# A change to a kernel

A Trainium2 kernel in raw Bass. Each change is traced through the code before it is run; then its result is given, and at the end why.

## The inputs

From the reference program:

~~~python
D_MODEL = 1024
BATCH = 1
SEQ = 256
DEPTH = 1
DEC_BATCH = 8
DEC_SEQ = 1
PAST_LEN = 2048
PAGE_SIZE = 128
A_HEADS = 8
HEAD_DIM = 64
A_WIDTH = A_HEADS * HEAD_DIM
PATTERNS = ((128, 1), (512, 4), (2048, 16))
MAX_WINDOW = 2048
BLOCK = 128
NUM_BUCKETS = 32
MAX_DISTANCE = 2048
SCALE = HEAD_DIM ** -0.5
NEG = -1e30
R_HEADS = 8
R_HEAD = 64
R_WIDTH = R_HEADS * R_HEAD
DECAY_LORA = 64
AAA_LORA = 64
GATE_LORA = 128
GN_EPS = 64e-5
N_RWKV_COLS = 3 * R_WIDTH + DECAY_LORA + AAA_LORA + GATE_LORA
N_IN_COLS = 3 * A_WIDTH + N_RWKV_COLS + 2 * D_MODEL
N_EXPERTS = 32
TOP_K = 4
D_EXPERT = D_MODEL
SWIGLU_LIMIT = 7.0
SWIGLU_ALPHA = 1.702
MOE_BLOCK = 128
RMS_EPS = 1e-6
kernel_name = 'dilated_rwkv7_moe_hybrid_step'
_drawn_inputs = setup_inputs
def setup_inputs(seed: int = 0) -> dict:
    key = jax.random.key(seed)
    ks = iter(jax.random.split(key, 40))
    nrm = lambda shape, scale: jax.random.normal(next(ks), shape, jnp.float32) * scale
    wbuf = min(MAX_WINDOW, PAST_LEN)
    L = DEPTH
    return {
        'x_prompt': nrm((BATCH, SEQ, D_MODEL), 1.0),
        'x_sample': nrm((DEC_BATCH, DEC_SEQ, D_MODEL), 1.0),
        'cache_k': nrm((L, DEC_BATCH, wbuf, A_HEADS, HEAD_DIM), 1.0),
        'cache_v': nrm((L, DEC_BATCH, wbuf, A_HEADS, HEAD_DIM), 1.0),
        'state_wkv': nrm((L, DEC_BATCH, R_HEADS, R_HEAD, R_HEAD), 0.3),
        'state_shift': nrm((L, DEC_BATCH, N_RWKV_COLS), 1.0),
        'rel_bias': nrm((NUM_BUCKETS, A_HEADS), 0.3),
        'ln1': 1.0 + nrm((L, D_MODEL), 0.01),
        'w_in': nrm((L, D_MODEL, N_IN_COLS), D_MODEL ** -0.5),
        'rwkv_mu': jax.random.uniform(next(ks), (L, N_RWKV_COLS), jnp.float32),
        'w0': jax.random.uniform(next(ks), (L, R_WIDTH), jnp.float32, -4.0, 1.0),
        'w_decay_up': nrm((L, DECAY_LORA, R_WIDTH), 0.5 * DECAY_LORA ** -0.5),
        'a0': nrm((L, R_WIDTH), 0.1),
        'w_a_up': nrm((L, AAA_LORA, R_WIDTH), AAA_LORA ** -0.5),
        'w_g_up': nrm((L, GATE_LORA, R_WIDTH), GATE_LORA ** -0.5),
        'k_k': 0.85 + nrm((L, R_WIDTH), 0.05),
        'k_a': 1.0 + nrm((L, R_WIDTH), 0.05),
        'r_k': nrm((L, R_HEADS, R_HEAD), 0.1),
        'gn_w': 1.0 + nrm((L, R_WIDTH), 0.01),
        'gn_b': nrm((L, R_WIDTH), 0.01),
        'w_branch_a': nrm((L, A_WIDTH, D_MODEL), A_WIDTH ** -0.5),
        'w_branch_b': nrm((L, R_WIDTH, D_MODEL), R_WIDTH ** -0.5),
        'w_out': nrm((L, D_MODEL, D_MODEL), D_MODEL ** -0.5),
        'ln2': 1.0 + nrm((L, D_MODEL), 0.01),
        'w_router': nrm((L, D_MODEL, N_EXPERTS), D_MODEL ** -0.5),
        'b_router': nrm((L, N_EXPERTS), 0.01),
        'w_gate_up': nrm((L, N_EXPERTS, D_MODEL, 2 * D_EXPERT), D_MODEL ** -0.5),
        'b_gate_up': nrm((L, N_EXPERTS, 2 * D_EXPERT), 0.01),
        'w_down': nrm((L, N_EXPERTS, D_EXPERT, D_MODEL), D_EXPERT ** -0.5),
        'b_down': nrm((L, N_EXPERTS, D_MODEL), 0.01),
        'ln_f': 1.0 + nrm((D_MODEL,), 0.01),
    }
def setup_inputs(seed=0):
    import zlib
    import numpy as np
    out = dict(_drawn_inputs(seed))
    spreads = {}
    factors = {'ln1': 2.77,
     'gn_w': 21.521,
     'gn_b': 36.812,
     'b_gate_up': 23.156,
     'b_down': 64.0,
     'ln_f': 166.049,
     'ln2': 4.089,
     'b_router': 4.273}
    for name, (base, spread) in spreads.items():
        noise = np.random.default_rng([zlib.crc32(name.encode()), seed]).standard_normal(out[name].shape)
        drawn = base * np.exp(spread * noise) if base else spread * noise
        out[name] = __import__('jax').numpy.asarray(drawn.astype(out[name].dtype))
    for name, factor in factors.items():
        out[name] = (out[name] * factor).astype(out[name].dtype)
    return out
~~~

## The kernel

This version passes the check below. Parts that the changes do not touch are left out, as marked.

~~~python
import concourse.bass as bass
from concourse import mybir
from contextlib import ExitStack
import numpy as np
F32 = mybir.dt.float32
I32 = mybir.dt.int32
ALU = mybir.AluOpType
ACT = mybir.ActivationFunctionType
AX = mybir.AxisListType
D = 1024
S = 256
NB = 8
T = S + NB
ROWS = [128, 128, NB]
NM = len(ROWS)
KD = D // 128
H = 8
E64 = 64
PAST = 2048
CA, CR, CG = 12, 14, 16
# ... lines 21 to 23 left out
SCALE = E64 ** -0.5
DECAY = float(np.exp(-0.5))
CH = 32
NCH = S // CH
NE = 32
FE = 1024
SLOT = 64
# ... lines 31 to 35 left out
KT = [128, 96, 97]
KO = [0, 128, 224]
NKEY = 321
P_LN1, P_MU, P_W0, P_A0, P_KK, P_KA, P_RK, P_GW, P_GB, P_N = 0, 8, 22, 26, 30, 34, 38, 42, 46, 50
CONST_NAMES = ["ident", "ones", "head_sum", "head_mean", "lo8", "up8", "up16", "up32", "strict", "incl",
               "neg_incl", "before", "slots", "idstack", "quad"]
def shape_constants():
# ... lines 43 to 45 left out
    m = {
        "ident": p == c, "ones": p >= 0 * c, "head_sum": same(64), "head_mean": same(64) / 64.0,
# ... lines 48 to 61 left out
    dist_s = np.concatenate([128 - np.arange(128), 512 - 4 * np.arange(96), 2048 - 16 * np.arange(96), [0]])
    out = []
    for dist, rows in ((dist_p, H), (dist_s, NB * H)):
        hot = (np.arange(32)[:, None] == bucket(np.maximum(dist, 0))[None, :]).astype(np.float32)
        n = count(dist)
        log = np.where(n > 0, np.log(np.maximum(n, 1).astype(np.float32)), np.float32(NEG)).astype(np.float32)
        out += [hot, np.ascontiguousarray(np.broadcast_to(log, (rows, len(dist))))]
    return {"c_mats": mats, "c_hot_p": out[0], "c_log_p": out[1], "c_hot_s": out[2], "c_log_s": out[3],
            "c_own": (np.arange(128)[:, None] % 32 == np.arange(512)[None, :] // 64).astype(np.float32)}
def psum_jobs():
    jobs = ["par", "ssT"] + [f"hT{m}{g}" for m in range(NM) for g in range(2)]
# ... lines 73 to 85 stand in the diff
              "MT", "AV", "HG", "Y0", "Rp"):
        jobs += [f"{k}{m}{par}" for m, par in grp]
    jobs += [f"TZ{c}" for c in range(NCH)]
    jobs += [x for c in range(1, NCH) for x in (f"st{c}", f"ma{c - 1}")] + ["ma7"]
    jobs += [f"yt{c}" for c in range(1, NCH)] + ["wkv", "sy"]
    jobs += [f"mu{c}" for c in range(4)] + [f"va{c}" for c in range(4)]
    jobs += [f"mb{d}" for d in range(KD)]
    jobs += ["wo2", "wo00", "wo01", "ht20", "ht21", "wo10", "wo11", "ro2", "ht00", "ht01", "ro0", "ht10", "ht11", "ro1"]
    jobs += ["rk", "gT"] + [f"bd{m}{g}" for m in range(NM) for g in range(2)]
    return jobs
FIXED_BANK = {"gT": 2, "bd00": 3, "bd01": 4, "bd10": 5, "bd11": 6, "bd20": 7, "bd21": 2}
# ... lines 97 to 102 left out
def build(nc, A, O):
    jobs = psum_jobs()
    assert len(set(jobs)) == len(jobs)
    bank = {j: FIXED_BANK.get(j, n % 8) for n, j in enumerate(jobs)}
    turn = {}
    for j in jobs:
        turn[j] = 1 + sum(bank[i] == bank[j] for i in turn)
    with ExitStack() as ctx:
        def sb(name, n, dt=F32, parts=128):
            return ctx.enter_context(nc.sbuf_tensor(name, [parts, n], dt))
        def sem(name):
            return ctx.enter_context(nc.semaphore(name))
        RING = sb("ring", 24576)
        WORK = sb("work", 28600)
        PS = [ctx.enter_context(nc.psum_tensor(f"ps{b}", [128, 512], F32)) for b in range(8)]
        def view(base, off, *dims):
            n = int(np.prod(dims))
            v = base[:, off:off + n]
            if len(dims) > 1:
                names = "abcd"[:len(dims)]
                v = v.rearrange("p (" + " ".join(names) + ") -> p " + " ".join(names),
                                **{k: d for k, d in zip(names[1:], dims[1:])})
            return v
        def bc(ap, at, n):
            ap = ap.unsqueeze(at)
            shape = list(ap.shape)
            shape[at] = n
            return ap.broadcast_to(shape)
        mats = view(WORK, 0, len(CONST_NAMES), 128)
        C = {n: mats[:, i, :] for i, n in enumerate(CONST_NAMES)}
# ... lines 133 to 139 left out
        parT = small(P_N)
# ... lines 141 to 147 left out
        relb = small(H)
        relb64 = small(NB, H)
        sqs = small(4, NB)
        svT = small(6, 4, NB)
        negm = small(H, 2)
        lsum = small(H, 2)
        rinv = small(H, 2)
        nms = small(1)
        lss = small(1)
        ris = small(1)
# ... lines 158 to 160 left out
        qkvT = view(WORK, 2792, CA, T)
# ... lines 162 to 165 left out
        oaT = view(WORK, 19688, 4, T)
        wlora = view(WORK, 19688, 2, 512)
        e = [view(WORK, 20744 + 1024 * i, 4, S) for i in range(6)]
# ... lines 169 to 173 left out
        bT = view(WORK, 10184 + 2112, 4, T)
        scanX = view(WORK, 20744 + 4096, 4 * NCH, 2 * CH)
        Y0 = view(WORK, 17576, 4, S)
        Rp = view(WORK, 17576 + 1024, 4, S)
        svn = view(WORK, 17048, 5, 512)
        svn5 = view(WORK, 13352, 512)
        S1 = view(WORK, 2792, 16, E64)
        S1t = view(WORK, 2792 + 1024, 16, E64)
        svec = view(WORK, 2792 + 2048, 6, E64)
        u1 = view(WORK, 2792 + 2048 + 384, 16)
        mixT = view(WORK, 17576, KD, T)
        WIN = [view(RING, 6144 * i, KD, GC * 128) for i in range(2)]
        vn = view(RING, 0, NM, 512)
# ... lines 187 to 193 stand in the diff
        PROD = [view(RING, 10240, 3, 512), view(RING, 23040, 3, 512)]
        Vb = [view(RING, 3072, 3, 512), view(RING, 4608, 3, 512), Kb[0], view(RING, 6144, 3, 512),
              view(RING, 7680, 3, 512), Kb[1], PROD[0], PROD[1]]
        B3 = view(RING, 12288, H, 384)
        shn = view(RING, 15360, RC)
        scanY = view(RING, 15360, 4 * NCH, 2 * CH)
        pts = view(RING, 15360, 3, NB, 32)
        pvm = view(RING, 15360 + 768, 2, 512)
# ... lines 202 to 207 stand in the diff
        ss = view(WORK, 20744, RC)
        hot_p = view(WORK, 20744 + 1792, NREL)
        log_p = view(WORK, 20744 + 1792 + 383, NREL)
        hot_s = view(WORK, 20744 + 1792 + 766, NKEY)
        log_s = view(WORK, 20744 + 1792 + 766 + 321, NKEY)
        arr = [view(RING, 2048 * i, 4, 4, 128) for i in range(10)]
        natV = view(RING, 20480, 2, 512)
        natK = view(RING, 20480 + 1024, 2, 512)
        natC = view(RING, 20480 + 2048, 2, 512)
        natB = view(RING, 20480 + 3072, 2, 512)
        aA, aAT, aL1T, aL2T, aBrk, aBrb, aAuk, aA2, aA2T, aI = arr
        HG = aA2
        AV = view(RING, 2048 * 2, 4, 4, 64)
        TT = view(RING, 0, NCH, 4, 128)
        Zc = view(RING, 2048 * 2, NCH, 4, 64)
        STd = view(RING, 2048 * 3, 4, 4, 128)
        STe = view(RING, 2048 * 9, 4, 4, 128)
        stc = [view(RING, 2048 * 6 + 256 * i, 4, 64) for i in range(NCH + 1)]
        del stc
        stc = [view(RING, 2048 * 6 + 256 * i, 4, 64) for i in range(NCH)]
        wkvn = view(WORK, 20744 + 3072, 4, 128)
        wa = view(RING, 2048 * 4, 4, D)
        wb = view(RING, 2048 * 7, 4, D)
        wo = view(RING, 0, KD, D)
# ... lines 232 to 234 left out
        UNIT = [view(RING, 2048 * u, 2048) for u in (6, 9, 10, 11, 4, 5, 7, 8, 0, 1, 2, 3)]
# ... lines 236 to 272 left out
        full = [sem(f"bank{b}_full") for b in range(8)]
        evac = [sem(f"bank{b}_evacuated") for b in range(8)]
        SEM = {}
        def S_(name):
            if name not in SEM:
                SEM[name] = sem(name)
            return SEM[name]
        def take(eng, job):
            eng.wait_ge(full[bank[job]], turn[job])
        def after(eng, *names):
            for job in names:
                eng.wait_ge(evac[bank[job]], turn[job])
        def psum(job, *dims, parts=128):
            return view(PS[bank[job]], 0, *dims)[:parts]
        class Chain:
            def __init__(self, eng, name):
                self.eng, self.sem, self.n = eng, S_(name), 0
            def __call__(self, ins):
                self.n += 1
                ins.then_inc(self.sem, 1)
                self.eng.wait_ge(self.sem, self.n)
            def free(self, ins, job):
                ins.then_inc(evac[bank[job]], 1)
                self.eng.wait_ge(evac[bank[job]], turn[job])
            def ready(self, ins, name, n=1):
                ins.then_inc(S_(name), 1)
                self.eng.wait_ge(S_(name), n)
# ... lines 300 to 305 left out
        def _(sp):
            def load(dst, src, name):
                sp.dma_start(dst, src).then_inc(S_(name), 16)
            def wait_pe(job):
                sp.wait_ge(full[bank[job]], turn[job])
# ... lines 311 to 354 left out
            for m in range(2):
                sp.dma_start(O["pk"][0, 0, m * 128:(m + 1) * 128].rearrange("s h d -> s (h d)"), kn[:, m, :]).then_inc(S_("st_out"), 16)
            sp.dma_start(O["sk"][0, :, 0].rearrange("b h d -> b (h d)"), kn[:NB, 2, :]).then_inc(S_("st_out"), 16)
# ... lines 358 to 365 left out
            for m in range(2):
                sp.dma_start(O["pv"][0, 0, m * 128:(m + 1) * 128].rearrange("s h d -> s (h d)"), vn[:, m, :]).then_inc(S_("st_out"), 16)
            sp.dma_start(O["sv"][0, :, 0].rearrange("b h d -> b (h d)"), vn[:NB, 2, :]).then_inc(S_("st_out"), 16)
# ... lines 369 to 373 left out
            for v in (6, 7):
                sp.wait_ge(S_("s_red"), v + 1)
# ... lines 376 to 401 left out
            def load_expert(ex, free):
                for k in range(KD):
                    free(k + 1)
                    sp.dma_start(UNIT[k], wgu[bass.ds(ex, 1), k * 128:(k + 1) * 128, :].rearrange("a p n -> p (a n)")).then_inc(S_(f"ld_u{k}"), 16)
                for u in range(4):
                    free(KD + u + 1)
# ... lines 408 to 425 left out
        def _(act):
            A_ = Chain(act, "act_step")
            def evacuate(job, dst, src, func=ACT.Copy, **kw):
                take(act, job)
                A_.free(nc.scalar.activation(dst, src, func, **kw), job)
            def root(sums, name):
                for m in range(NM):
                    n = ROWS[m]
                    A_.ready(nc.scalar.activation(rs1[:n, m:m + 1], sums[:n, m:m + 1], ACT.Sqrt, bias=eps[:n], scale=1.0 / D), name, m + 1)
            act.wait_ge(S_("eps"), 1)
            for m in range(NM):
                n = ROWS[m]
                act.wait_ge(S_(f"ld_x{m}"), 16)
                A_.ready(nc.scalar.activation(XS[:n, m, :], X[:n, m, :], ACT.Square, accum_out=sq1[:n, m:m + 1]),
                         "sumsq", m + 1)
            root(sq1, "rms1")
            evacuate("par", parT, psum("par", P_N))
            evacuate("ssT", ssT, psum("ssT", CR, NB))
            def project(*groups):
                for n in [g * GC + j for g in groups for j in range(GC)]:
                    job = f"pr{n}"
                    if n < CA:
                        evacuate(job, qkvT[:, n, :], psum(job, T))
                    elif n < CA + CR:
                        evacuate(job, rcT[:, n - CA, :], psum(job, T))
                    else:
                        evacuate(job, sgT[:, n - CA - CR, :], psum(job, T), ACT.Sigmoid)
            project(2, 3, 4, 0)
            act.wait_ge(S_("xr_ready"), 1)
            A_.ready(nc.scalar.activation(xr[0:64, 12, :], xr[0:64, 12, :], ACT.Tanh), "lora_in", 1)
            A_.ready(nc.scalar.activation(xr[:, 13, :], xr[:, 13, :], ACT.Sigmoid), "lora_in", 2)
            act.wait_ge(S_("scan_zero"), 1)
            for c in range(4):
                job = f"lw{c}"
                take(act, job)
                col = parT[:, P_W0 + c:P_W0 + c + 1]
                A_(nc.scalar.activation(sgs[:, c, :], psum(job, T)[:, S:T], ACT.Sigmoid, bias=col))
                dst = scanX[:, c * NCH:(c + 1) * NCH, CH:2 * CH]
                A_.free(nc.scalar.activation(dst, psum(job, T)[:, 0:S].rearrange("p (a b) -> p a b", b=CH),
                                             ACT.Sigmoid, bias=col), job)
            for c in range(4):
                evacuate(f"la{c}", aT[:, c, :], psum(f"la{c}", T), ACT.Sigmoid, bias=parT[:, P_A0 + c:P_A0 + c + 1])
            for c in range(4):
                evacuate(f"lg{c}", gT_[:, c, :], psum(f"lg{c}", T))
            project(1)
            act.wait_ge(S_("kk_max"), 1)
            A_.ready(nc.scalar.activation(bT, bT, ACT.Sqrt), "kk_norm", 1)
            act.wait_ge(S_("scan_done"), 1)
            cur = scanY[:, :, CH:2 * CH]
            prv = scanY[:, :, CH - 1:2 * CH - 1]
            r3 = lambda t: t.rearrange("p c (n b) -> p (c n) b", b=CH)
            A_.ready(nc.scalar.activation(r3(e[0]), cur, ACT.Exp, scale=-DECAY), "decays", 1)
            A_.ready(nc.scalar.activation(r3(e[1]), prv, ACT.Exp, scale=-DECAY), "decays", 2)
            A_.ready(nc.scalar.activation(r3(e[2]), cur, ACT.Exp, scale=DECAY), "decays", 3)
# ... lines 480 to 499 stand in the diff
                    v = ssb[:, h % 2, c0:c1]
                    ins = nc.scalar.activation(v, v, ACT.Exp, bias=negm[:, h, t:t + 1], accum_out=lsum[:, h, t:t + 1])
                    A_.ready(ins, "probs", 2 * h + t + 1)
# ... lines 503 to 515 stand in the diff
                evacuate(f"tK{m}", natK[:, m, :], psum(f"tK{m}", 512))
            for k, dst in (("A2T", aA2T), ("LX", aAT), ("LX2", aA2), ("AV", None), ("HG", None)):
                for g, (m, pr) in enumerate(GRP):
                    job = f"{k}{m}{pr}"
                    if k == "AV":
                        evacuate(job, AV[:, g], psum(job, 4, 64))
                    elif k == "HG":
                        evacuate(job, HG[:, g], psum(job, 4, 128))
                    else:
                        evacuate(job, dst[:, g], psum(job, 4, 128))
            act.wait_ge(S_("std_zero"), 2)
            for c in range(NCH - 1):
                after(act, f"st{c}") if c else act.wait_ge(S_("state"), 1)
                d = STd[:, c] if c < 4 else STe[:, c - 4]
                A_(nc.scalar.activation(d[0:64, :, 0:64], stc[c][0:64], ACT.Copy))
                A_.ready(nc.scalar.activation(d[64:128, :, 64:128], stc[c][64:128], ACT.Copy), "std", c + 1)
            evacuate("wkv", wkvn[:64], psum("wkv", 4, 128, parts=64))
            act.dma_start(O["pwkv"][0, 0].rearrange("(c a) v k -> v c a k", a=2),
                          wkvn[:64].rearrange("p c (a k) -> p c a k", a=2)).then_inc(S_("st_wkv"), 16)
            for c in range(4):
                after(act, f"mu{c}")
                A_.ready(nc.scalar.activation(e4w[:, c, :], YT[:, c, :], ACT.Square), "y_sq", c + 1)
            for c in range(4):
                evacuate(f"va{c}", e4w[:, c, :], psum(f"va{c}", T), ACT.Sqrt, bias=gn_eps)
            def rms2(i):
                m = MORDER[i]
                n = ROWS[m]
                after(act, "wo2" if m == 2 else f"wo{m}1")
                A_(nc.scalar.activation(h2[:n, m, :], acc[:n, m, :], ACT.Square, accum_out=sq1[:n, m:m + 1]))
                A_.ready(nc.scalar.activation(rs1[:n, m:m + 1], sq1[:n, m:m + 1], ACT.Sqrt, bias=eps[:n], scale=1.0 / D), "rms2", i + 1)
            def h2_T(m):
                for g in range(2):
                    evacuate(f"ht{m}{g}", h2T[:, 4 * g:4 * g + 4, m * 128:m * 128 + ROWS[m]], psum(f"ht{m}{g}", 4, ROWS[m]))
# ... lines 549 to 555 left out
            for i, m in enumerate(MORDER):
                n = ROWS[m]
                act.wait_ge(S_("sel_r"), i + 1)
                A_.ready(nc.scalar.activation(rexp[:n, m, :], lgt[:n, m, 0:NE], ACT.Exp, bias=ngm[:n, m:m + 1]), "r_exp", i + 1)
            def gathered(it):
                act.wait_ge(S_("xg_full"), it + 1)
                nc.scalar.activation(xg, PS[0][:, :], ACT.Copy).then_inc(S_("xg_out"), 1)
            def gathered_T(it):
                act.wait_ge(S_("xgT_full"), it + 1)
                nc.scalar.activation(xgT, PS[1][:, :].rearrange("p (c s) -> p c s", c=4), ACT.Copy).then_inc(S_("xgT_out"), 1)
            gathered(0)
            gathered_T(0)
            evacuate("gT", gateT[:NE], psum("gT", NM, 128, parts=NE))
            act.wait_ge(S_("moe_zero"), 1)
            act.wait_ge(S_("npass"), 1)
            nc.scalar.activation(lss[:1], lss[:1], ACT.Copy).then_inc(S_("y_out"), 1)
            act.wait_ge(S_("y_out"), 1)
            nc.scalar.activation(lss[:1], lss[:1], ACT.Copy).then_inc(S_("selgT_out"), 1)
            passes = act.value_load(npass[0:1, 0:1], min_val=1, max_val=PASSES)
            with act.Fori(0, passes) as p:
                with act.Fori(0, NE) as ex:
# ... lines 577 to 581 left out
                    nc.scalar.activation(selgT, PS[5][:, 0:384], ACT.Copy).then_inc(S_("selgT_out"), 1)
                    gathered_T(it + 1)
                    act.wait_ge(S_("actT_full"), it + 1)
                    nc.scalar.activation(actT, PS[4][:, :].rearrange("p (c s) -> p c s", c=4), ACT.Copy).then_inc(S_("actT_out"), 1)
                    act.wait_ge(S_("unit_used"), it * 12 + 24)
                    nc.scalar.activation(yS, PS[5][:, :], ACT.Copy).then_inc(S_("y_out"), 1)
            act.wait_ge(S_("acc_final"), 1)
            for m in range(NM):
                n = ROWS[m]
                A_.ready(nc.scalar.activation(h2[:n, m, :], acc[:n, m, :], ACT.Square, accum_out=sq1[:n, m:m + 1]), "sumsq3", m + 1)
# ... lines 592 to 599 left out
        def _(pool):
# ... lines 601 to 604 left out
            pool.dma_start(bvec_d, bc(bvec[:H], 1, 128)).then_inc(S_("st_bv"), 16)
            pool.wait_ge(S_("st_bv"), 16)
            pool.dma_start(B3[:, :, 128:384], bass.AP(bvec_d.tensor, 127, [[NREL - 1, 128], [128 * NREL, H], [1, 256]])).then_inc(S_("ld_B3"), 16)
            pool.dma_start(B3[:, :, 0:128], bass.AP(bvec_d.tensor, 255, [[NREL - 1, 128], [128 * NREL, H], [1, 128]])).then_inc(S_("ld_B3"), 16)
# ... lines 609 to 611 left out
            for b in range(NB):
                after(pool, f"qb{b}")
                pool.wait_ge(S_(f"ld_k{b % 2}"), 64 * (b // 2 + 1))
                if b >= 2:
                    pool.wait_ge(S_("s_red"), b - 1)
# ... lines 617 to 620 left out
            pool.wait_ge(full[bank["s7"]], turn["s7"])
# ... lines 622 to 653 left out
        def _(dve):
            V = Chain(dve, "dve_step")
            v = nc.vector
            def tt(out, a, b, op):
                return v.tensor_tensor(out, a, b, op)
# ... lines 659 to 668 left out
            for m in range(NM):
                n = ROWS[m]
                for g in range(2):
                    job = f"hT{m}{g}"
                    take(dve, job)
                    V.free(tt(hT[:, g * 4:(g + 1) * 4, m * 128:m * 128 + n], psum(job, 4, n),
                              parc(P_LN1 + 4 * g, 4, n), ALU.mult), job)
            V(v.memset(RING[96:128, 18432:21504], 0.0))
            V.ready(v.memset(mcount, 0.0), "kv_zero", 1)
            after(dve, "ssT", *[f"pr{CA + c}" for c in range(CR)])
            V(tt(xr[:, :, 1:S], rcT[:, :, 0:S - 1], rcT[:, :, 1:S], ALU.subtract))
            V(v.tensor_scalar(xr[:, :, 0:1], rcT[:, :, 0:1], -1.0, None, ALU.mult))
            V(tt(xr[:, :, S:T], ssT, rcT[:, :, S:T], ALU.subtract))
            V(tt(xr, xr, parc(P_MU, CR), ALU.mult))
            V.ready(tt(xr, xr, rcT, ALU.add), "xr_ready", 1)
            take(dve, "bvp")
            V.free(tt(bvec[:H], psum("bvp", NREL, parts=H), log_p[:H], ALU.add), "bvp")
            take(dve, "bvs")
            V.free(tt(biasS[:64], psum("bvs", NKEY, parts=64), log_s[:64], ALU.add), "bvs")
            V.ready(v.memset(mcount, 0.0), "bvec", 1)
            for g in range(4):
                job, n = f"sh{g}", (4 if g < 3 else 2) * 128
                take(dve, job)
                V.free(v.tensor_copy(shn[:9, g * 512:g * 512 + n], psum(job, n, parts=9)), job)
# ... lines 693 to 696 left out
            after(dve, *[f"lw{c}" for c in range(4)])
            src, dst = scanX, scanY
            for i, reach in enumerate((1, 2, 4, 8, 16)):
                ins = tt(dst[:, :, CH:2 * CH], src[:, :, CH:2 * CH], src[:, :, CH - reach:2 * CH - reach], ALU.add)
                V.ready(ins, "scan_done", 1) if i == 4 else V(ins)
# ... lines 702 to 705 left out
            rT, kT, vT = xr[:, 0:4], xr[:, 4:8], xr[:, 8:12]
            V(tt(kkn, kT, parc(P_KK), ALU.mult))
            V.ready(tt(bT, kkn, kkn, ALU.mult), "kk_sq", 1)
            after(dve, *[f"la{c}" for c in range(4)])
            for c in range(4):
                take(dve, f"nk{c}")
                V.free(v.tensor_scalar(bT[:, c, :], psum(f"nk{c}", T), 1e-24, None, ALU.max), f"nk{c}")
            V.ready(v.memset(mcount, 0.0), "kk_max", 1)
            V(v.scalar_tensor_tensor(e4w, aT, -1.0, kT, ALU.add, ALU.mult))
            V(tt(e4w, e4w, parc(P_KA), ALU.mult))
            V(tt(kT, kT, e4w, ALU.add))
            dve.wait_ge(S_("kk_norm"), 1)
            V(v.reciprocal(bT, bT))
            V(tt(kkn, kkn, bT, ALU.mult))
            V(tt(bT, kkn, aT, ALU.mult))
            dve.wait_ge(S_("decays"), 5)
            for i, t in enumerate((kkn, bT, kT, vT, rT)):
                V(v.tensor_copy(svT[:, 1 + i], t[:, :, S:T]))
            V(v.tensor_copy(pcs, e[0][:, :, CH - 1:S:CH]))
            V(tt(e[1], kkn[:, :, 0:S], e[1], ALU.mult))
            V(tt(e[0], rT[:, :, 0:S], e[0], ALU.mult))
            V(tt(e[5], kT[:, :, 0:S], e[2], ALU.mult))
            V(tt(e[2], bT[:, :, 0:S], e[2], ALU.mult))
            V(tt(e[4], kT[:, :, 0:S], e[3], ALU.mult))
            V.ready(v.scalar_tensor_tensor(e[3], e[3], -1.0, bT[:, :, 0:S], ALU.mult, ALU.mult), "products", 1)
            V(tt(bT, rT, kT, ALU.mult))
            V.ready(tt(bT, bT, parc(P_RK), ALU.mult), "rk", 1)
            def score(h):
                take(dve, f"s{h}")
                if h >= 2:
                    take(dve, f"pt{h - 2}")
                w = ssb[:, h % 2, :]
                V.free(v.scalar_tensor_tensor(w, psum(f"s{h}", 384), SCALE, B3[:, h, :], ALU.mult, ALU.add), f"s{h}")
                V(v.tensor_reduce(negm[:, h, 0:1], w[:, 0:128], AX.X, ALU.max, negate=True))
                V.ready(v.tensor_reduce(negm[:, h, 1:2], w[:, 128:384], AX.X, ALU.max, negate=True), "scores", h + 1)
            def normalise(h):
                dve.wait_ge(S_("probs"), 2 * h + 2)
                V(v.reciprocal(rinv[:, h, :], lsum[:, h, :]))
                V(v.tensor_scalar(ssb[:, h % 2, 0:128], ssb[:, h % 2, 0:128], rinv[:, h, 0:1], None, ALU.mult))
                V.ready(v.tensor_scalar(ssb[:, h % 2, 128:384], ssb[:, h % 2, 128:384], rinv[:, h, 1:2], None, ALU.mult),
                        "pn", h + 1)
            def reduce_b(b):
                dve.wait_ge(S_("pool_prod"), b + 1)
                src = PROD[b % 2].rearrange("p t (h d) -> p t h d", h=H)
                V.ready(v.tensor_reduce(scs[:, :, b * H:(b + 1) * H], src, AX.X, ALU.add),
# ... lines 751 to 785 stand in the diff
                for k, dst in (("tC", natC), ("tB", natB)):
                    take(dve, f"{k}{m}")
                    V.free(v.tensor_copy(dst[:, m, :], psum(f"{k}{m}", 512)), f"{k}{m}")
            dve.wait_ge(S_("st_out"), 16 * 6)
            dve.wait_ge(S_("st_sh"), 32)
            def masked(kind, *pairs):
                for g, (m, pr) in enumerate(GRP):
                    job = f"{kind}{m}{pr}"
                    take(dve, job)
                    for n, (dst, mask) in enumerate(pairs):
                        ins = tt(dst[:, g], psum(job, 4, 128), bc(C[mask], 1, 4), ALU.mult)
                        V.free(ins, job) if n == len(pairs) - 1 else V(ins)
# ... lines 798 to 802 left out
            def each(kind, fn):
                for g, (m, pr) in enumerate(GRP):
                    job = f"{kind}{m}{pr}"
                    take(dve, job)
                    V.free(fn(g, psum(job, 4, 128)), job)
            def sample_sum(kind, q):
                dve.wait_ge(S_("s_t1" if kind == "u" else "s_t2"), q + 1)
                if kind == "u":
                    V.ready(v.tensor_reduce(u1, S1t, AX.X, ALU.add), "s_u1", q + 1)
                else:
                    V.ready(v.tensor_reduce(ysm[:, q, :], S1t, AX.X, ALU.add), "s_y", q + 1)
            sample_sum("u", 0)
            for g, (m, pr) in enumerate(GRP):
                job = f"A2{m}{pr}"
                take(dve, job)
                V(v.tensor_copy(aA2[:, g], psum(job, 4, 128)))
                V.free(tt(aI[:, g], psum(job, 4, 128), bc(C["ident"], 1, 4), ALU.add), job)
            for g, (m, pr) in enumerate(GRP):
                take(dve, f"A2T{m}{pr}")
                V.ready(tt(aAT[:, g], bc(C["ident"], 1, 4), aAT[:, g], ALU.subtract), "imat", g + 1)
            each("X1T", lambda g, p: v.tensor_copy(aA[:, g], p))
            each("A4", lambda g, p: tt(aI[:, g], p, bc(C["ident"], 1, 4), ALU.add))
            sample_sum("y", 0)
            each("X", lambda g, p: v.tensor_copy(aA2[:, g], p))
# ... lines 827 to 835 left out
            for kind in ("Y0", "Rp"):
                for g, (m, pr) in enumerate(GRP):
                    job = f"{kind}{m}{pr}"
                    take(dve, job)
                    q = slice(pr * 64, pr * 64 + 64)
                    tok = slice(m * 128, m * 128 + 128)
                    if kind == "Y0":
                        V.free(v.tensor_copy(Y0[q, :, tok], psum(job, 4, 128)[q]), job)
                    else:
                        V.free(tt(Rp[q, :, tok], psum(job, 4, 128)[q], e[0][q, :, tok], ALU.add), job)
            V.ready(v.memset(STd, 0.0), "std_zero", 1)
            V.ready(v.memset(STe, 0.0), "std_zero", 2)
            for c in range(NCH):
                job = f"TZ{c}"
                if c:
                    V(tt(dtmp, bc(C["idstack"][:, 0:64], 1, 4), pcs[:, :, c:c + 1].broadcast_to([128, 4, 64]), ALU.mult))
                take(dve, job)
                p2 = psum(job, 2, 4, 64)
                if c:
                    V(tt(TT[0:64, c, :, 0:64], p2[0:64, 0], dtmp[0:64], ALU.add))
                    V(tt(TT[64:128, c, :, 64:128], p2[64:128, 0], dtmp[64:128], ALU.add))
                V.free(v.tensor_copy(Zc[:, c], p2[:, 1]), job)
            V.ready(v.tensor_copy(stc[0], Zc[:, 0]), "state", 1)
            def merge(k, n, d):
                take(dve, f"{k}{d}")
# ... lines 861 to 893 left out
            def residual(m):
                n = ROWS[m]
                a = lambda g: acc[:n, m, g * 512:(g + 1) * 512]
                if m == 2:
                    take(dve, "wo2")
                    for j in range(4):
                        ins = tt(a(j % 2), PS[bank["wo2"]][32 * j:32 * j + n, :], a(j % 2), ALU.add)
# ... lines 901 to 935 left out
                V(v.scalar_tensor_tensor(posx[:, m, 0:NE], psum("rk", 4, NE)[:, m, :], 1.0, selr[:, m, :], ALU.add, ALU.mult))
            for m in range(NM):
                ins = v.tensor_scalar(sel[:ROWS[m], m, :], C["slots"][:ROWS[m], 0:SLOT], posx[:ROWS[m], m, 0:1], None, ALU.is_equal)
                V.ready(ins, "sel", 1) if m == 2 else V(ins)
            V.free(v.tensor_reduce(mcount, psum("rk", 4, NE)[:, 3, :], AX.X, ALU.max), "rk")
# ... lines 941 to 964 left out
            def accumulate(it, m):
                n = ROWS[m]
                dve.wait_ge(S_("cmb_full"), it * 3 + (m + 1))
                for g in range(2):
                    a = acc[:n, m, g * 512:(g + 1) * 512]
                    tt(a, PS[CMB[m][g]][:n, :], a, ALU.add).then_inc(S_("acc_done"), 1)
            with dve.Fori(0, passes) as p:
                with dve.Fori(0, NE) as ex:
                    it = dve.snap(p * NE + ex)
                    dve.wait_ge(S_("gu_full"), it + 1)
                    v.tensor_scalar(gt, PS[2][:, :], LIMIT, None, ALU.min).then_inc(S_("gt"), 1)
                    v.tensor_scalar(up, PS[3][:, :], LIMIT, -LIMIT, ALU.min, ALU.max).then_inc(S_("up"), 1)
# ... lines 977 to 982 left out
                    v.scalar_tensor_tensor(up, up, 1.0, gt, ALU.add, ALU.mult).then_inc(S_("upgt"), 1)
# ... lines 984 to 988 left out
                    for m in range(NM):
                        n = ROWS[m]
                        v.tensor_scalar(selg[:n, m, :], C["slots"][:n], posx[:n, m, bass.ds(it, 1)],
# ... lines 992 to 1000 left out
            for m in range(NM):
                n = ROWS[m]
                dve.wait_ge(S_("rms3"), m + 1)
                V(v.reciprocal(rs1[:n, m:m + 1], rs1[:n, m:m + 1]))
# ... lines 1005 to 1007 left out
        def _(pe):
            mm = nc.tensor.matmul
            def give(job):
                if turn[job] > 1:
                    pe.wait_ge(evac[bank[job]], turn[job] - 1)
            def done(ins, job):
                ins.then_inc(full[bank[job]], 1)
            def transposes(job, pieces, width, parts=128):
                give(job)
                for n, src in enumerate(pieces):
                    rows = src.shape[0]
                    last = nc.tensor.transpose(PS[bank[job]][:parts, n * width:n * width + rows], src, C["ident"][:rows, :rows])
                done(last, job)
# ... lines 1021 to 1025 left out
            for m in range(NM):
                pe.wait_ge(S_("xs"), m + 1)
                for g in range(2):
                    transposes(f"hT{m}{g}", [XS[:ROWS[m], m, (4 * g + c) * 128:(4 * g + c + 1) * 128] for c in range(4)], ROWS[m])
            after(pe, "hT20", "hT21")
            def project(*groups):
                for g in groups:
                    gi = GROUPS.index(g)
                    pe.wait_ge(S_(f"ld_win{gi}"), 16)
                    for j in range(GC):
                        job = f"pr{g * GC + j}"
                        give(job)
                        for k in range(KD):
                            last = mm(psum(job, T), WIN[gi % 2][:, k, j * 128:(j + 1) * 128], hT[:, k, :], start=k == 0, stop=k == KD - 1)
                        done(last, job)
# ... lines 1041 to 1043 left out
            give("bvp")
            done(mm(psum("bvp", NREL, parts=H), relb[:32, :], hot_p[:32], start=True, stop=True), "bvp")
            give("bvs")
            done(mm(psum("bvs", NKEY, parts=64), relb64[:32].rearrange("p a b -> p (a b)"), hot_s[:32], start=True, stop=True), "bvs")
            for g in range(4):
                transposes(f"sh{g}", [rcT[:, c, S - 1:T] for c in range(4 * g, min(4 * g + 4, CR))], 128, NB + 1)
            project(0)
            pe.wait_ge(S_("ld_lora"), 48)
            pe.wait_ge(S_("lora_in"), 2)
            for k, lo, hi, w, src in (("lw", 0, 64, 0, 12), ("la", 64, 128, 0, 12), ("lg", 0, 128, 1, 13)):
                for c in range(4):
                    give(f"{k}{c}")
                    done(mm(psum(f"{k}{c}", T), wlora[lo:hi, w, c * 128:(c + 1) * 128], xr[lo:hi, src, :], start=True, stop=True), f"{k}{c}")
            project(1)
            pe.wait_ge(S_("kk_sq"), 1)
# ... lines 1059 to 1079 stand in the diff
                w = psum(f"s{h}", 384)
                mm(w[:, 0:128], qkvT[q, h // 2, 0:128], qkvT[q, 4 + h // 2, 0:128], start=True, stop=True)
# ... lines 1082 to 1087 stand in the diff
                pe.wait_ge(S_("pn"), h + 1)
                transposes(f"pt{h}", [ssb[:, h % 2, 128 * t:128 * t + 128] for t in range(3)], 128)
                if h % 2:
                    job = f"ov{h // 2}"
                    give(job)
                    for hh in (h - 1, h):
                        after(pe, f"pt{hh}")
                        q = slice((hh % 2) * 64, (hh % 2) * 64 + 64)
# ... lines 1096 to 1127 stand in the diff
                for g in range(2):
                    last = mm(psum("sv", 4, 2, 4)[:, c, g, :], pvm[:, g, c * 128:(c + 1) * 128], C["quad"][:, 0:4], start=True, stop=True)
            done(last, "sv")
            for m in range(2):
                tok = slice(m * 128, m * 128 + 128)
                transposes(f"tV{m}", [xr[:, 8 + c, tok] for c in range(4)], 128)
                transposes(f"tK{m}", [e[1][:, c, tok] for c in range(4)], 128)
                transposes(f"tC{m}", [e[4][:, c, tok] for c in range(4)], 128)
                transposes(f"tB{m}", [e[3][:, c, tok] for c in range(4)], 128)
            def heads(kind, fn, *waits):
                for g, (m, pr) in enumerate(GRP):
                    job = f"{kind}{m}{pr}"
                    for w in waits:
                        after(pe, f"{w}{m}{pr}")
                    if kind == "X1T":
                        pe.wait_ge(S_("imat"), g + 1)
                    give(job)
                    for hh in range(4):
                        last = fn(psum(job, 4, 128)[:, hh, :], g, m, pr, hh)
                    done(last, job)
# ... lines 1148 to 1165 left out
            heads("X", prod(aA, aI), "X1T", "A4")
            heads("XT", prod(aI, aA))
            heads("LX", prod(aL1T, aA2), "X")
# ... lines 1169 to 1172 left out
            after(pe, "tV1", "tK1", "tC1", "tB1")
            head = lambda pr, hh: slice((2 * hh + pr) * 64, (2 * hh + pr) * 64 + 64)
            for g, (m, pr) in enumerate(GRP):
                job = f"AV{m}{pr}"
                give(job)
                for hh in range(4):
                    last = mm(psum(job, 4, 64)[:, hh, :], aAuk[:, g, hh, :], natV[:, m, head(pr, hh)], start=True, stop=True)
                done(last, job)
# ... lines 1181 to 1194 left out
            for m in range(2):
                chunks = range(4 * m, 4 * m + 4)
                for c in chunks:
                    give(f"TZ{c}")
                for h in range(H):
# ... lines 1200 to 1220 left out
            for c in range(1, NCH):
                job = f"st{c}"
                after(pe, f"TZ{c}")
                after(pe, f"st{c - 1}") if c > 1 else pe.wait_ge(S_("state"), 1)
# ... lines 1225 to 1300 left out
            rk = psum("rk", 4, NE)
# ... lines 1302 to 1318 left out
                    last = nc.tensor.transpose(PS[1][:, c * 128:(c + 1) * 128], xg[:, c * 128:(c + 1) * 128], C["ident"])
                last.then_inc(S_("xgT_full"), 1)
            def bank_free(b):
                pe.wait_ge(evac[b], max(turn[j] for j in jobs if bank[j] == b))
# ... lines 1323 to 1373 left out
                        last = nc.tensor.transpose(PS[5][:, m * 128:(m + 1) * 128], selg[:, m, :], C["ident"])
# ... lines 1375 to 1378 left out
                        last = nc.tensor.transpose(PS[4][:, c * 128:(c + 1) * 128], up[:, c * 128:(c + 1) * 128], C["ident"])
# ... lines 1380 to 1411 left out
~~~

## The check

Each version is built for the chip and then run in the instruction-level simulator with its race detector on. The run must end, and the outputs must be finite and agree with the reference within bounds. A version can fail by a data race, a semaphore race, a deadlock, NaN or inf, wrong values, a read of memory that it has not written, or a refusal by the build. The simulator fills memory that was never written with NaN and refuses most reads of bytes that still belong to an earlier tile.

## Change 1, to the kernel above

~~~diff
--- before.py
+++ after.py
@@ -73,13 +73,13 @@
     pr = lambda *groups: [f"pr{g * GC + j}" for g in groups for j in range(GC)]
     jobs += pr(2, 3, 4) + ["bvp", "bvs"] + [f"sh{g}" for g in range(4)] + pr(0)
     jobs += [f"lw{c}" for c in range(4)] + [f"la{c}" for c in range(4)] + [f"lg{c}" for c in range(4)] + pr(1)
-    jobs += [f"nk{c}" for c in range(4)] + pr(5)
-    jobs += ["qn"] + [f"qb{b}" for b in range(NB)] + [f"kn{m}" for m in range(NM)] + pr(6)
-    jobs += [f"vn{m}" for m in range(NM)] + [f"sx{v}" for v in range(6)] + ["s0", "s1"]
+    jobs += [f"nk{c}" for c in range(4)] + ["qn"] + [f"kn{m}" for m in range(NM)] + pr(5)
+    jobs += [f"qb{b}" for b in range(NB)] + pr(6) + [f"vn{m}" for m in range(NM)]
+    jobs += ["sst", "s0", "s1"] + [f"sx{v}" for v in range(6)] + ["spt"]
     for h in range(H):
         jobs += [f"s{h + 2}"] * (h + 2 < H) + [f"pt{h}"] + [f"ov{h // 2}"] * (h % 2)
-        jobs += ["sst"] * (h == 5) + ["spt"] * (h == 7)
-    jobs += [f"bo{c}" for c in range(4)] + ["pv0", "pv1", "sv"]
+        jobs += [f"bo{h - 4}"] * (h >= 4) + ["pv0"] * (h == 4) + ["pv1"] * (h == 6)
+    jobs += ["sv"]
     jobs += [f"{k}{m}" for m in range(2) for k in ("tV", "tK", "tC", "tB")]
     grp = [(m, par) for m in range(2) for par in range(2)]
     for k in ("Auk", "Brk", "Aub", "Brb", "A8", "A2", "A2T", "X1T", "A4", "X", "XT", "LX", "X2", "X2T", "LX2",
@@ -187,7 +187,6 @@
         ssb = view(RING, 1536, 2, 384)
         ptb = view(RING, 2304, 2, 384)
         qB = view(RING, 6144, NB, 512)
-        qn = view(RING, 11776, 512)
         own = view(RING, 11776, 512)
         Kb = [view(RING, 18432 + 1536 * i, 3, 512) for i in range(2)]
         kn = view(RING, 21504, NM, 512)
@@ -202,6 +201,7 @@
         biasS = view(RING, 17408, NKEY)
         s64 = view(RING, 17729, NKEY)
         scs = view(RING, 18050, 3, 64)
+        qn = view(RING, 17729, 512)
         X = view(RING, 18432, NM, D)
         XS = view(RING, 18432 + 3072, NM, D)
         bvec = view(WORK, spare, NREL)
@@ -480,20 +480,27 @@
             act.wait_ge(S_("rest_sum"), 1)
             A_.ready(nc.scalar.activation(e[3], e[3], ACT.Exp, scale=-DECAY), "decays", 4)
             A_.ready(nc.scalar.activation(svT[:, 0], sgs, ACT.Exp, scale=-DECAY), "decays", 5)
+            evacuate("qn", qn[:NB, :], psum("qn", 512, parts=NB))
+            for m in range(NM):
+                evacuate(f"kn{m}", kn[:ROWS[m], m, :], psum(f"kn{m}", 512, parts=ROWS[m]))
             project(5)
-            evacuate("qn", qn[:NB, :], psum("qn", 512, parts=NB))
             for b in range(NB):
                 evacuate(f"qb{b}", qB[:, b, :], psum(f"qb{b}", 512))
             act.dma_start(own, A["c_own"]).then_inc(S_("ld_own"), 16)
-            for m in range(NM):
-                evacuate(f"kn{m}", kn[:ROWS[m], m, :], psum(f"kn{m}", 512, parts=ROWS[m]))
             project(6)
             for m in range(NM):
                 evacuate(f"vn{m}", vn[:ROWS[m], m, :], psum(f"vn{m}", 512, parts=ROWS[m]))
+            act.wait_ge(S_("s_scores"), 1)
+            A_.ready(nc.scalar.activation(s64[:64], s64[:64], ACT.Exp, bias=nms[:64], accum_out=lss[:64]), "s_probs", 1)
             for v in range(6):
                 evacuate(f"sx{v}", svn[:NB, v, :] if v < 5 else svn5[:NB], psum(f"sx{v}", 512, parts=NB))
             act.dma_start(sv_d[:, 0:5], svn[:NB]).then_inc(S_("st_sv"), 16)
             act.dma_start(sv_d[:, 5], svn5[:NB]).then_inc(S_("st_sv"), 16)
+            act.wait_ge(S_("pts_zero"), 1)
+            take(act, "spt")
+            for t in range(3):
+                ins = nc.scalar.activation(pts[:KT[t], t, :, 0:H], psum("spt", 3, NB, H)[:KT[t], t], ACT.Copy)
+                A_.free(ins, "spt") if t == 2 else A_(ins)
             for h in range(H):
                 act.wait_ge(S_("scores"), h + 1)
                 for t, (c0, c1) in enumerate(((0, 128), (128, 384))):
@@ -503,13 +510,6 @@
                 if h >= 2:
                     take(act, f"ov{h // 2 - 1}")
                 evacuate(f"pt{h}", ptb[:, h % 2, :], psum(f"pt{h}", 384))
-            act.wait_ge(S_("s_scores"), 1)
-            A_.ready(nc.scalar.activation(s64[:64], s64[:64], ACT.Exp, bias=nms[:64], accum_out=lss[:64]), "s_probs", 1)
-            act.wait_ge(S_("pts_zero"), 1)
-            take(act, "spt")
-            for t in range(3):
-                ins = nc.scalar.activation(pts[:KT[t], t, :, 0:H], psum("spt", 3, NB, H)[:KT[t], t], ACT.Copy)
-                A_.free(ins, "spt") if t == 2 else A_(ins)
             act.wait_ge(S_("st_out"), 16 * 6)
             for m in range(2):
                 evacuate(f"tV{m}", natV[:, m, :], psum(f"tV{m}", 512))
@@ -751,35 +751,40 @@
                         "s_red", b + 1)
             V.ready(v.memset(pts, 0.0), "pts_zero", 1)
             dve.wait_ge(S_("ld_B3"), 32)
-            for b in range(3):
+            after(dve, f"qb{NB - 1}")
+            for b in range(NB):
                 reduce_b(b)
+            take(dve, "sst")
+            V.free(v.scalar_tensor_tensor(s64[:64], psum("sst", NKEY, parts=64), SCALE, biasS[:64], ALU.mult, ALU.add), "sst")
+            V.ready(v.tensor_reduce(nms[:64], s64[:64], AX.X, ALU.max, negate=True), "s_scores", 1)
             score(0)
+            dve.wait_ge(S_("s_probs"), 1)
+            V(v.reciprocal(ris[:64], lss[:64]))
+            V.ready(v.tensor_scalar(s64[:64], s64[:64], ris[:64], None, ALU.mult), "s_pn", 1)
+            def own_columns(g):
+                if g == 0:
+                    dve.wait_ge(S_("ld_own"), 16)
+                take(dve, f"pv{g}")
+                V.free(tt(pvm[:, g, :], psum(f"pv{g}", 512), own, ALU.mult), f"pv{g}")
+            def bonus(c):
+                take(dve, f"bo{c}")
+                V.free(tt(bT[:, c, :], psum(f"bo{c}", T), vT[:, c, :], ALU.mult), f"bo{c}")
+                V(v.tensor_scalar(bT[:, c, :], bT[:, c, :], parT[:, P_GB + c:P_GB + c + 1], None, ALU.add))
+            def attended(c):
+                take(dve, f"ov{c}")
+                V.free(v.tensor_copy(oaT[:, c, 0:S], psum(f"ov{c}", S)), f"ov{c}")
             for h in range(H):
                 if h + 1 < H:
                     score(h + 1)
                 normalise(h)
                 if h >= 3 and h % 2:
-                    take(dve, f"ov{h // 2 - 1}")
-                    V.free(v.tensor_copy(oaT[:, h // 2 - 1, 0:S], psum(f"ov{h // 2 - 1}", S)), f"ov{h // 2 - 1}")
-                if h + 3 < NB:
-                    reduce_b(h + 3)
-                if h == 6:
-                    take(dve, "sst")
-                    V.free(v.scalar_tensor_tensor(s64[:64], psum("sst", NKEY, parts=64), SCALE, biasS[:64], ALU.mult, ALU.add), "sst")
-                    V.ready(v.tensor_reduce(nms[:64], s64[:64], AX.X, ALU.max, negate=True), "s_scores", 1)
-            dve.wait_ge(S_("s_probs"), 1)
-            V(v.reciprocal(ris[:64], lss[:64]))
-            V.ready(v.tensor_scalar(s64[:64], s64[:64], ris[:64], None, ALU.mult), "s_pn", 1)
-            take(dve, "ov3")
-            V.free(v.tensor_copy(oaT[:, 3, 0:S], psum("ov3", S)), "ov3")
-            for c in range(4):
-                take(dve, f"bo{c}")
-                V.free(tt(bT[:, c, :], psum(f"bo{c}", T), vT[:, c, :], ALU.mult), f"bo{c}")
-                V(v.tensor_scalar(bT[:, c, :], bT[:, c, :], parT[:, P_GB + c:P_GB + c + 1], None, ALU.add))
-            dve.wait_ge(S_("ld_own"), 16)
-            for g in range(2):
-                take(dve, f"pv{g}")
-                V.free(tt(pvm[:, g, :], psum(f"pv{g}", 512), own, ALU.mult), f"pv{g}")
+                    attended(h // 2 - 1)
+                if h >= 5:
+                    bonus(h - 5)
+                if h == 5 or h == 7:
+                    own_columns((h - 5) // 2)
+            attended(3)
+            bonus(3)
             take(dve, "sv")
             V.free(v.tensor_copy(oaT[:, :, S:T], psum("sv", 4, NB)), "sv")
             for m in range(2):
@@ -1059,21 +1064,23 @@
             for c in range(4):
                 give(f"nk{c}")
                 done(mm(psum(f"nk{c}", T), C["head_sum"], bT[:, c, :], start=True, stop=True), f"nk{c}")
+            def natural(name, at):
+                for m in range(NM):
+                    transposes(f"{name}{m}", [qkvT[:, at + c, m * 128:m * 128 + ROWS[m]] for c in range(4)], 128, ROWS[m])
+            transposes("qn", [qkvT[:, c, S:T] for c in range(4)], 128, NB)
+            natural("kn", 4)
             project(5)
-            transposes("qn", [qkvT[:, c, S:T] for c in range(4)], 128, NB)
             after(pe, "qn")
             for b in range(NB):
                 give(f"qb{b}")
                 done(mm(psum(f"qb{b}", 512), C["ident"][:NB, b:b + 1].broadcast_to([NB, 128]), qn[:NB, :], start=True, stop=True), f"qb{b}")
-            def natural(name, at):
-                for m in range(NM):
-                    transposes(f"{name}{m}", [qkvT[:, at + c, m * 128:m * 128 + ROWS[m]] for c in range(4)], 128, ROWS[m])
-            natural("kn", 4)
             project(6)
             natural("vn", 8)
-            pe.wait_ge(S_("rk"), 1)
-            for x in range(6):
-                transposes(f"sx{x}", [svT[:, x, c, :] for c in range(4)], 128, NB)
+            pe.wait_ge(S_("s_red"), NB)
+            give("sst")
+            for t in range(3):
+                last = nc.tensor.transpose(PS[bank["sst"]][:64, KO[t]:KO[t] + KT[t]], scs[:KT[t], t, :], C["ident"][:KT[t], :KT[t]])
+            done(last, "sst")
             def score(h):
                 q = slice((h % 2) * 64, (h % 2) * 64 + 64)
                 give(f"s{h}")
@@ -1082,6 +1089,26 @@
                 done(mm(w[:, 128:384], qkvT[q, h // 2, 128:256], qkvT[q, 4 + h // 2, 0:256], start=True, stop=True), f"s{h}")
             score(0)
             score(1)
+            pe.wait_ge(S_("rk"), 1)
+            for x in range(6):
+                transposes(f"sx{x}", [svT[:, x, c, :] for c in range(4)], 128, NB)
+            pe.wait_ge(S_("s_pn"), 1)
+            give("spt")
+            for t in range(3):
+                last = nc.tensor.transpose(PS[bank["spt"]][:KT[t], t * 64:t * 64 + 64], s64[:64, KO[t]:KO[t] + KT[t]], C["ident"][:64, :64])
+            done(last, "spt")
+            def decode(g):
+                if g == 0:
+                    after(pe, "spt")
+                for j in range(4):
+                    pe.wait_ge(S_(f"ld_v{4 * g + j}"), 64)
+                job = f"pv{g}"
+                give(job)
+                for t in range(3):
+                    for j in range(4):
+                        last = mm(psum(job, 512)[32 * j:32 * j + 32], pts[:KT[t], t, 4 * g + j, :], Vb[4 * g + j][:KT[t], t, :],
+                                  start=t == 0, stop=t == 2)
+                done(last, job)
             for h in range(H):
                 if h + 2 < H:
                     score(h + 2)
@@ -1096,32 +1123,12 @@
                         mm(psum(job, S)[q, :], vn[:, 0, hh * 64:hh * 64 + 64], ptb[:, hh % 2, 0:256], start=True, stop=False)
                         last = mm(psum(job, S)[q, 128:256], vn[:, 1, hh * 64:hh * 64 + 64], ptb[:, hh % 2, 256:384], start=False, stop=True)
                     done(last, job)
-                if h == 5:
-                    pe.wait_ge(S_("s_red"), NB)
-                    give("sst")
-                    for t in range(3):
-                        last = nc.tensor.transpose(PS[bank["sst"]][:64, KO[t]:KO[t] + KT[t]], scs[:KT[t], t, :], C["ident"][:KT[t], :KT[t]])
-                    done(last, "sst")
-                if h == 7:
-                    pe.wait_ge(S_("s_pn"), 1)
-                    give("spt")
-                    for t in range(3):
-                        last = nc.tensor.transpose(PS[bank["spt"]][:KT[t], t * 64:t * 64 + 64], s64[:64, KO[t]:KO[t] + KT[t]], C["ident"][:64, :64])
-                    done(last, "spt")
-            for c in range(4):
-                give(f"bo{c}")
-                done(mm(psum(f"bo{c}", T), C["head_sum"], bT[:, c, :], start=True, stop=True), f"bo{c}")
-            after(pe, "spt")
-            for g in range(2):
-                for j in range(4):
-                    pe.wait_ge(S_(f"ld_v{4 * g + j}"), 64)
-                job = f"pv{g}"
-                give(job)
-                for t in range(3):
-                    for j in range(4):
-                        last = mm(psum(job, 512)[32 * j:32 * j + 32], pts[:KT[t], t, 4 * g + j, :], Vb[4 * g + j][:KT[t], t, :],
-                                  start=t == 0, stop=t == 2)
-                done(last, job)
+                if h >= 4:
+                    job = f"bo{h - 4}"
+                    give(job)
+                    done(mm(psum(job, T), C["head_sum"], bT[:, h - 4, :], start=True, stop=True), job)
+                if h == 4 or h == 6:
+                    decode((h - 4) // 2)
             after(pe, "pv0", "pv1")
             give("sv")
             for c in range(4):
~~~

### Trace

1. Hunks in order.
 - `psum_jobs`: `qn`, `kn*` move before `pr(5)`; `sst`, `s0`, `s1`, `sx*`, `spt` come before the head loop; `bo*`, `pv*` go inside it. Touches `bank` and `turn`.
 - `qn` view: RING 11776 becomes RING 17729.
 - ACT: `qn`, `kn` evacuations before `project(5)`; `s_probs` Exp before `sx`; `spt` copies into `pts` before the head loop.
 - DVE: waits for `qb7`, all eight `reduce_b` first, then `sst`, `score(0)`, `s_pn`; `attended`, `bonus`, `own_columns` in the loop.
 - PE: the same reordering; `decode(g)` split over h=4 and h=6.

2. Does the job list still match PE issue order? New list after `pr(1)`: nk0-3, qn, kn0-2, pr30-35, qb0-7, pr36-41, vn0-2, sst, s0, s1, sx0-5, spt. PE issues nk, qn, `natural("kn", 4)`, project(5), qb, project(6), vn, sst, score(0), score(1), sx, spt: identical. Loop: h=0 s2 pt0; h=1 s3 pt1 ov0; h=4 s6 pt4 bo0 pv0; h=5 s7 pt5 ov2 bo1; h=6 pt6 bo2 pv1; h=7 pt7 ov3 bo3; then sv. PE's loop body has the order score, pt, ov, bo, decode, so it agrees. No job was added or dropped, so `n % 8` for everything from `tV0` on, each bank's total, and the literal `PS[0]` to `PS[5]` uses are unaffected.

3. Are `qn` and `kn` inputs ready, now that project(5) no longer stands between? `qn` reads qkvT chunks 0-3 (group 0). PE passed `pe.wait_ge(S_("lora_in"), 2)`, which ACT raises after `project(2, 3, 4, 0)`. `kn` reads chunks 4-7, so pr6 and pr7 of group 1 matter. With pr6 at index i, nk2 is i+8 and nk3 is i+9; `give("nk2")` waits for pr6's evacuation and `give("nk3")` for pr7's. Both precede `kn0`. Closed by bank reuse rather than by a named wait.

4. Who else owns RING 17729..18241? `s64` is 17729..18050, `scs` 18050..18242; `biasS` ends at 17408+321 = 17729, scanY at 17408, shn at 17152, X begins at 18432. So the collision is only with `s64` and `scs`. First writes there are `reduce_b(0)` into `scs`, then the `sst` result into `s64`. PE reads `qn` in all eight qb matmuls. DVE has `after(dve, f"qb{NB - 1}")` before `reduce_b`; ACT frees qb7 only after `full` for qb7, and PE matmuls complete in program order by the Trainium skill's tensor-engine page. Thus all eight reads end first. A wait on qb7 covers qb0 to qb6.

5. Was the move needed, and is the old place clean? GC is 6 (42 chunks over 7 groups); WIN[1] is 6144..12288 and group 5 (gi=5) uses it. The new early `qn` would have hit group 5's weights at 11776, but it lies elsewhere now. `own` at 11776 is loaded by ACT after the qb evacuations, hence after project(5). `kn` at 21504..23040 overlaps only XS, whose transposes were finished long before.

6. Does the up-front reduction hang? Pool's product b waits for qb b, `ld_k` and, for b>=2, `s_red >= b-1`; DVE provides these in order. PE reaches `pe.wait_ge(S_("s_red"), NB)` after project(6) and vn, so stores waiting on vn are not held behind it. ACT evacuates vn before waiting for `s_scores`. The SP lines loading K are left out; the printed lines show no loop.

7. sst to spt, with sst at index j. `give("sst")` needs pr37 freed; s0 needs pr38. sx5 is j+8, sst's bank, freed by DVE before `score(0)`. spt is j+9, s0's bank, freed in `score(0)`, which precedes DVE's `s_probs` wait. ACT gives `s_probs` as soon as `s_scores` is up, without needing sx. PE then waits `s_pn`, and ACT takes spt after the sx evacuations. No cycle. The sx destinations follow project(6), so hT is free of reads; `rk` is waited before sx, ordering svT and, later, bT.

8. Loop, first trips. s2 = j+10 needs s1, freed by DVE `score(1)` at h=0. pt0 = j+11 needs sx0. At h=1, ov0 = j+14 needs sx3, and `after(pe, pt0/pt1)` needs ACT, which has `scores` 1 and 2. DVE `score(2)` takes pt0 before reusing `ssb[0]`. These are all available.

9. Middle trips. bo0 = j+22 needs ov0 = j+14: DVE `attended(0)` at h=3, before its own h=4. pv0 = j+23 needs s4, freed at h=3. s7 = j+24 needs pt2. bo1 = j+27 needs ov1: `attended(1)` at DVE h=5, after `normalise(5)`, whose `pn` 6 PE has already waited for. Can `bonus(0)` or `own_columns(0)` at DVE h=5 wait on a later PE job? bo0 and pv0 were issued at PE h=4; neither does.

10. Last trips. pv1 = j+30 needs bo0, freed at DVE h=5. pt7 = j+31 needs pv0, freed by `own_columns(0)`. bo3 = j+33 needs pt5; sv = j+34 needs ov2, freed by `attended(2)` at h=7. DVE's `bonus(2)` and `own_columns(1)` at h=7 use jobs of PE h=6. ACT's `take(act, ov...)` before rewriting `ptb` is unaltered.

11. V loads at h=4. Does `decode(0)` read filled buffers? It waits `ld_v0..3 >= 64`. Vb[6] and Vb[7] reuse PROD, guarded by printed `s_red` 7 and 8; the waits of v=0..5 are left out. `after(pe, "spt")` orders `pts`, and ACT waited `pts_zero`. pv accumulates one chain per 32-partition quadrant, the independence that the skill's PSUM page states.

12. Other overlaps. Pool's later work waits `full` of s7; all qkvT reads (qn, kn, vn, scores) precede s7 on PE. `attended` writes oaT over wlora, read far earlier. `bonus(c)` rewrites only `bT[:, c]` after bo c. pvm at 16128..17152 is disjoint from pts, and sv follows both pv evacuations. natV over Vb[5] and natB over Vb[7] are written only after transposes issued behind sv.

13. Weighing. No fault survived. The riskiest new access is `qn` sharing bytes with `s64` and `scs`, closed by `after(dve, f"qb{NB - 1}")`; the tightest order is kn after pr7, closed by nk3's `give`. What remains is the unseen SP waits before the earlier V loads and K loads. The forecast is that it should pass.

Verdict before the run: it passes the check (chance of passing: 88 in 100).

### Result

The version passed the check.

## Why change 1 passed

A near version failed with a data race:

~~~text
RaceCondition: Single-core race (core 0)
WRITE(ring) without proper synchronization with prior op READ(ring) which is PE instruction #383, but this WRITE is only synchronized with PE instructions through #376.
Prior Instruction I-2867 :  PE Matmult wait:S[bank5_evacuated]>=9 out=[dt.float32@ps5_set:[[512, 128], [1, 512]]] in=[dt.float32@ring_set+17729:[[24576, 8], [1, 512]], dt.float32@work_set+7:[[28600, 8], [0, 128]]] start_tensor_calc=True stop_tensor_calc=True tile_size=(32, 128) tile_position=(0, 0)  update:S[bank5_full]++1
[cut]
~~~

From that version to this one:

~~~diff
--- before.py
+++ after.py
@@ -752,4 +752,5 @@
             V.ready(v.memset(pts, 0.0), "pts_zero", 1)
             dve.wait_ge(S_("ld_B3"), 32)
+            after(dve, f"qb{NB - 1}")
             for b in range(NB):
                 reduce_b(b)
~~~

The easiest place to break was the new `qn = view(RING, 17729, 512)`. It covers 17729 to 18241 and shares bytes with `s64` (17729 to 18050) and `scs` (18050 to 18242). All eight `reduce_b` calls now come first on DVE, while PE may still be reading `qn` for the later `qb` broadcasts.

The line that keeps it right is `after(dve, f"qb{NB - 1}")`. `qb7` is evacuated only once its matmul has signalled `full`. PE matmuls complete in program order (the Trainium skill, TensorE page), so every read of `qn` ends before `reduce_b(0)` writes `scs`.

The near version lacked just that line. Its message names PE #383, reading `ring_set+17729` as 8 by 512 with `work_set+7`, which is `ident` column 7, so that read is `qb7`. The write was ordered only through #376, seven instructions earlier and therefore likely `qb0`. That fits `reduce_b(0)`, whose wait on `pool_prod` reaches back only to Pool's `after(pool, f"qb{b}")` for b = 0. The message does not name the writer, so `scs` as its target is likely.

The rule, from the message: a write needs synchronization with another engine's prior read of the same bytes.

On a chip. No chip run of this version is shown, and a pass in the simulator leaves that open.

The trace in hindsight. Step 4 decided it: it found the sharing of `qn` with `s64` and `scs` and closed it with the line that the near version lacked. Its words that the collision is "only with `s64` and `scs`" are false: `aA2T` and a `UNIT` view (each 16384 to 18432) and `wb` (14336 to 18432) cover these bytes too, in later phases.

Step 5 is false where it says `kn` "overlaps only XS". `kn` is 21504 to 23040 and also meets `natK` (21504 to 22528), `natC` (22528 to 23552) and `UNIT` views at 20480 and 22528. Those are later users. ACT waits on `st_out` before it writes `natK`. DVE writes `natC` before its own `dve.wait_ge(S_("st_out"), 16 * 6)` in the printed order, so the printed lines do not show what orders that write behind the store of `kn[:NB, 2, :]`.

The bank distances in steps 3 and 7 to 10 recount correctly.

Steps 6 and 11 left open the SP waits for K and the earlier V loads; the pass settles these for the simulator only.

To carry over. When a buffer is moved onto bytes that another engine writes later, check that the first such write waits for the last read of the moved buffer, not only for the first of a series of reads.
